# A change to a kernel

A Trainium2 kernel in Tile. Each change is traced through the code before it is run; then its result is given, and at the end why.

## The inputs

From the reference program:

~~~python
D_MODEL = 1024
BATCH = 1
SEQ = 256
DEPTH = 2
DEC_BATCH = 1
DEC_SEQ = 1024
PAST_LEN = 128
N_MIXERS = 2
N_ATTN_LAYERS = (DEPTH + 1) // 2
N_CONV_LAYERS = DEPTH // 2
HEAD_DIM = 64
N_HEADS = D_MODEL // HEAD_DIM
N_KV_HEADS = 4
GROUP = N_HEADS // N_KV_HEADS
Q_DIM = N_HEADS * HEAD_DIM
KV_DIM = N_KV_HEADS * HEAD_DIM
QKV_DIM = Q_DIM + 2 * KV_DIM
Q_BLOCK = 128
GRID_W = 64
ROPE_AXIS_DIM = HEAD_DIM // 2
ROPE_THETA = 10000.0
CONV_WIDTH = 31
CONV_PAD = CONV_WIDTH // 2
FFN_DIM = ((8 * D_MODEL + 3 * 256 - 1) // (3 * 256)) * 256
RMS_EPS = 1e-6
LN_EPS = 1e-5
kernel_name = "hybrid_axial_gqa_conformer_encoder"
_first_inputs = setup_inputs
_narrow_inputs = setup_inputs
~~~

The reference program's inputs, by name, type and shape:

~~~text
x_prompt: float32 [1, 256, 1024]
x_sample: float32 [1, 1024, 1024]
attn_norm_g: float32 [1, 1024]
w_qkv: float32 [1, 1024, 1536]
q_norm_g: float32 [1, 64]
k_norm_g: float32 [1, 64]
w_o: float32 [1, 1024, 1024]
conv_norm_g: float32 [1, 1024]
conv_w_in: float32 [1, 1024, 2048]
conv_b_in: float32 [1, 2048]
dw_w: float32 [1, 31, 1024]
dw_b: float32 [1, 1024]
conv_ln_g: float32 [1, 1024]
conv_ln_b: float32 [1, 1024]
conv_w_out: float32 [1, 1024, 1024]
conv_b_out: float32 [1, 1024]
ffn_norm_g: float32 [2, 1024]
w_gate: float32 [2, 1024, 2816]
w_up: float32 [2, 1024, 2816]
w_down: float32 [2, 2816, 1024]
final_norm_g: float32 [1024]
~~~

## The kernel

This version passes the check below. Parts that the changes do not touch are left out, as marked.

~~~python
from contextlib import ExitStack
import numpy as np
import concourse.bass as bass
import concourse.tile as tile
from concourse import mybir
from concourse.masks import make_identity
from concourse._compat import with_exitstack
F32 = mybir.dt.float32
F32R = mybir.dt.float32r
I32 = mybir.dt.int32
AF = mybir.ActivationFunctionType
ALU = mybir.AluOpType
AX = mybir.AxisListType
PSUM = bass.MemoryType.PSUM
DRAM = bass.MemoryType.DRAM
P = 128
D = 1024
NK = D // P
SP, SS = 256, 1024
T = SP + SS
NT = T // P
HD = 64
FF = 2816
CW = 31
PAD = CW // 2
RMS_EPS = 1e-6
LN_EPS = 1e-5
SLOT = 688
(R_CONV, R_F0, R_F1, R_DWB, R_LNG, R_LNB, R_BOUT, R_BA, R_BG, R_DW) = range(10)
NROW = R_DW + CW
class Half:
    def __init__(self, lo, hi):
        self.lo, self.hi = lo, hi
        self.len = hi - lo
        self.n = self.len // 2
        self.per = next(k for k in (3, 4) if self.n % k == 0 and self.n // k <= P)
        self.w = self.n // self.per
        self.nst = 2 * self.per
HA, HB = Half(0, 640), Half(640, 1280)
CA, CB = Half(0, 624), Half(624, 1280)
GAP = PAD + 1
WEIGHTS, RAW, THIRDS = 5, 4, 2
FOLLOW = 2
LAG = 7
EARLY = 2
AHEAD = 2
SLOTS, SQUARES, LOADS = 48, 3, 3
RATE, RATE0 = 5, 4
WAIT = 12
PE_ACT = {mybir.EngineType.PE, mybir.EngineType.Activation}
PE_DVE = {mybir.EngineType.PE, mybir.EngineType.DVE}
@with_exitstack
def trunk(ctx: ExitStack, tc: tile.TileContext, a: dict):
    nc = tc.nc
    V, S, PE, GP = nc.vector, nc.scalar, nc.tensor, nc.gpsimd
    dram = ctx.enter_context(tc.tile_pool(name="dram", bufs=1, space=DRAM))
    q_d = [dram.tile([T, D], F32, name=f"q_d{i}") for i in range(2)]
    o_d = dram.tile([D, T], F32, name="o_d")
    x_d = dram.tile([D, T], F32, name="x_d")
    u_d, c_d = (dram.tile([P, NK, SLOT], F32, name=name) for name in ("u_d", "c_d"))
    w7_d = {(m, f): dram.tile([P, 7, D], F32, name=f"w7_{m}_{f}") for m in ("w_gate", "w_up") for f in range(0, FF // P, 2)}
    const = ctx.enter_context(tc.tile_pool(name="const", bufs=1))
    small = ctx.enter_context(tc.tile_pool(name="small", bufs=4))
    wp = ctx.enter_context(tc.tile_pool(name="wp", bufs=1))
    ident = const.tile([P, P], F32, name="ident")
    make_identity(nc, ident)
    ident_r = const.tile([P, P], F32R, name="ident_r")
    V.tensor_copy(out=ident_r, in_=ident)
    mean_m = const.tile([P, P], F32, name="mean_m")
    GP.memset(mean_m, 1.0 / D)
    ones = const.tile([P, 1], F32, name="ones")
    GP.memset(ones, 1.0)
    cols = const.tile([P, NK, NROW], F32, name="cols")
    def col(ct, r):
        return cols[:, ct, r:r + 1]
    def rsqrt(*args):
        for r in rsqrt_steps(*args):
            pass
        return r
    def rsqrt_steps(v, shape, scale, eps):
        rows = shape[0]
        w = small.tile([P, 8], F32, name="rs_w")[:rows, :shape[1]]
        V.tensor_scalar(out=w, in0=v, scalar1=scale, scalar2=eps, op0=ALU.mult, op1=ALU.add)
        r = small.tile([P, 8], F32, name="rs_r", bufs=5)[:rows, :shape[1]]
        yield r
        for _ in newton(w, r, *(small.tile([P, 8], dt, name=f"rs_{n}")[:rows, :shape[1]]
                                for n, dt in (("i", I32), ("y", I32), ("t", F32)))):
            yield r
        return r
# ... lines 90 to 96 left out
        for _ in range(3):
# ... lines 98 to 104 left out
    def split(dst_h, dst_l, src):
        S.copy(out=dst_h, in_=src)
        V.tensor_tensor(out=dst_l, in0=src, in1=dst_h.bitcast(F32), op=ALU.subtract)
    def split_scaled(dst_h, dst_l, src, g):
        S.activation(out=dst_h, in_=src, func=AF.Copy, scale=g)
        V.scalar_tensor_tensor(out=dst_l, in0=src, scalar=g, in1=dst_h.bitcast(F32), op0=ALU.mult, op1=ALU.subtract)
    def weights(src, g=None, room=None):
        raw = wp.tile([P, D], F32, tag="raw", bufs=RAW, name="raw")
        nk = src.shape[1]
        nc.sync.dma_start(raw.rearrange("p (k c) -> p k c", k=nk), src)
        pool, tag, bufs = room or (wp, "hl", WEIGHTS)
        hl = pool.tile([P, 2, D], F32R, tag=tag, bufs=bufs, name="hl")
        if g is None:
            split(hl[:, 0, :], hl[:, 1, :], raw)
        for k in range(nk if g is not None else 0):
            c = slice(k * D // nk, (k + 1) * D // nk)
            split_scaled(hl[:, 0, c], hl[:, 1, c], raw[:, c], g[:, k:k + 1])
        return hl
    def seven(src1, src2, keep=None):
        q = D // 2
        def parts(raw, at_k):
            n = 2 if at_k < 6 else 1
            if n == 2:
                hl = wp.tile([P, 2, D], F32R, tag="hl", bufs=WEIGHTS, name="hl")
            else:
                hl = hp.tile([P, 2, q], F32R, tag="h3", bufs=THIRDS, name="h3")
            flat = hl.rearrange("p h c -> p (h c)").bitcast(F32)
            if src1 is None:
                nc.sync.dma_start(flat, keep.rearrange("p n c -> p (n c)")[:, at_k * D:(at_k + n) * D])
                return hl
            split(hl[:, 0, :], hl[:, 1, :], raw)
            if keep is not None:
                nc.sync.dma_start(keep.rearrange("p n c -> p (n c)")[:, at_k * D:(at_k + n) * D], flat)
            return hl
        if src1 is None:
            t1, t3, t2, t4 = (parts(None, k) for k in (0, 2, 4, 6))
        else:
            a, b = (wp.tile([P, D], F32, tag="raw", bufs=RAW, name="raw") for _ in range(2))
# ... lines 143 to 145 left out
            third = hp.tile([P, q], F32, tag="third", bufs=THIRDS, name="third")
# ... lines 147 to 150 left out
            t3, t2, t4 = parts(a, 2), parts(b, 4), parts(third, 6)
        places = {1: (t1, 0), 2: (t1, q), 3: (t3, q), 4: (t2, q), 5: (t2, 0), 6: (t3, 0), 7: (t4, 0)}
        def of(i):
            t, c0 = places[i]
            return [(t[:, 0, c:c + P], t[:, 1, c:c + P]) for c in range(c0, c0 + q, P)]
        return of
    def x_rows(t):
        return a["x_prompt"][0, t * P:(t + 1) * P] if t < SP // P else a["x_sample"][0, t * P - SP:(t + 1) * P - SP]
    kvp = tc.alloc_tile_pool(name="kvp", bufs=1, side="right")
    k_h = kvp.tile([P, 4, T], F32R, name="k_h")
    k_l = kvp.tile([P, 4, T], F32R, name="k_l")
    v_hl = kvp.tile([P, NT, 4, 2, HD], F32R, name="v_hl")
    r_q = [[kvp.tile([P, NT // 2, 8], F32, name=f"r_q{cg}{b}") for b in range(2)] for cg in range(2)]
    pools = {}
    units = []
    js = [4, 5, 6, 7, 0, 1, 2, 3]
    for j in js:
        units.append((j, 0, 2, 0, 2, None))
        units += [(j, 2, 4, 2, 8, h) for h in range(2)]
    units += [(j, 6, 4, 2, 8, h) for j in js for h in range(2)]
    q2s, early = {}, []
    o_a, w_a = [], []
    def load_q(j, qt0, nq):
        if "at" in pools:
            q = pools["at"].tile([P, 4, 2, P], F32R, tag="q", bufs=3, name="q")
        else:
            first = wp.tile([P, 2, D], F32R, tag="hl", bufs=WEIGHTS, name="qs").rearrange("p h c -> p (h c)")
            q = first[:, :D].rearrange("p (n h c) -> p n h c", n=4, h=2)
            for h in range(2):
                q2s[j, qt0, h] = first[:, D + h * 512:D + (h + 1) * 512]
        src = q_d[j // 4][qt0 * P:(qt0 + nq) * P, j % 4 * 2 * P:(j % 4 + 1) * 2 * P]
        nc.sync.dma_start(q[:, :nq].rearrange("p n h c -> p n (h c)").bitcast(F32),
                          src.rearrange("(n p) c -> p n c", p=P))
        q2s[j, qt0] = q
    def turn_q(j, qt0, nq, h):
        w = nq * P
        q = q2s[j, qt0]
        pool, tag = pools["t"]
        ps = pool.tile([P, 512], F32R, tag=tag, name="trq")
        for i in range(nq):
            PE.transpose(ps[:, i * P:(i + 1) * P], q[:, i, h, :], ident_r)
        q2 = q2s.get((j, qt0, h))
        if q2 is None:
            q2 = pools["at"].tile([P, 512], F32R, tag=f"q2{h}", bufs=2, name=f"q2{h}")
        S.copy(out=q2[:, :w], in_=ps[:, :w].bitcast(F32))
        q2s[j, qt0, h] = q2
    class Unit:
        def __init__(self, spec):
            self.j, self.qt0, self.nq, self.kt0, self.nk, self.h = spec
            self.g = self.j // 2
            self.w = self.nk * P
            self.s, self.nm, self.l, self.p, self.pt = {}, {}, {}, {}, {}
            self.o = None
            heads = (0, 1) if self.h is None else (self.h,)
            tiles = [(h, i) for h in heads for i in range(self.nq)]
            per = 1024 // self.w
            self.tiles = [tiles[i:i + per] for i in range(0, len(tiles), per)]
        def score(self, n, midway):
            s = pools["s"].tile([P, 1024], F32, tag="s", name="s")
            runs = [(h, i, m * self.w + c, c) for m, (h, i) in enumerate(self.tiles[n])
                    for c in range(0, self.w, 512)]
            e = min(self.w, 512)
            for r, (h, i, at_c, c) in enumerate(runs):
                if 2 * r == len(runs):
                    midway()
                for part, kk in enumerate((k_h, k_l)):
                    PE.matmul(s[:, at_c:at_c + e], q2s[self.j, self.qt0, h][:, i * P:(i + 1) * P],
                              kk[:, self.g, self.kt0 * P + c:self.kt0 * P + c + e], start=part == 0, stop=part == 1)
            self.s[n] = s
        def peak(self, n):
            nm = small.tile([P, 4], F32, name="nm")
            s = self.s[n]
            for k, (h, i) in enumerate(self.tiles[n]):
                b, i = divmod(self.qt0 + i, NT // 2)
                head = self.j % 4 * 2 + h
                c = slice(k * self.w, (k + 1) * self.w)
                V.tensor_scalar(out=s[:, c], in0=s[:, c], scalar1=r_q[self.j // 4][b][:, i, head:head + 1],
                                scalar2=None, op0=ALU.mult, op1=ALU.min, accum_out=nm[:, k:k + 1])
            self.nm[n] = nm
        def soft(self, n):
            m = len(self.tiles[n])
            s, nm = self.s.pop(n), self.nm.pop(n)
            if "at" in pools:
                p = pools["at"].tile([P, 1024], F32, tag="p", bufs=12, name="p")
            elif len(early) < RAW:
                p = wp.tile([P, D], F32, tag="raw", bufs=RAW, name="p")
                early.append(p)
            else:
                if len(early) == RAW:
                    early.append(wp.tile([P, 2, D], F32, tag="hl", bufs=WEIGHTS, name="p"))
                    p = early[-1][:, 0]
                else:
                    p = early[-1][:, 1]
                early.append(early[-1])
            l = small.tile([P, 4], F32, name="l")
            for i in range(m):
                c = slice(i * self.w, (i + 1) * self.w)
                S.activation(out=p[:, c], in_=s[:, c], func=AF.Exp, bias=nm[:, i:i + 1], scale=-1.0,
                             accum_out=l[:, i:i + 1])
            self.l[n] = (p, l)
        def scale(self, n):
            m = len(self.tiles[n])
            p, l = self.l.pop(n)
            rl = small.tile([P, 4], F32, name="rl")
            V.reciprocal(out=rl[:, :m], in_=l[:, :m])
            for i in range(m):
                c = slice(i * self.w, (i + 1) * self.w)
                GP.tensor_scalar(out=p[:, c], in0=p[:, c], scalar1=rl[:, i:i + 1], scalar2=1.0, op0=ALU.mult,
                                 op1=ALU.mult)
                self.p[n * m + i] = p[:, c]
        def turn(self, kt):
            ps = pools["t"][0].tile([P, 512], F32, tag="pt", name="pt")
            for n in range(4):
                PE.transpose(ps[:, n * P:(n + 1) * P], self.p[n][:, kt * P:(kt + 1) * P], ident)
            ph = pools["at"].tile([P, 512], F32R, tag="ph", bufs=3, name="ph")
            pl = pools["at"].tile([P, 512], F32R, tag="pl", bufs=3, name="pl")
            split(ph, pl, ps)
            self.pt[kt] = (ph, pl)
        def values(self, kt):
            if kt == 0:
                self.o = pools["o"].tile([P, 512], F32, tag="o", name="o")
            vv = v_hl[:, self.kt0 + kt, self.g].rearrange("p l d -> p (l d)")
            ph, pl = self.pt.pop(kt)
            PE.matmul(self.o, vv, ph, start=kt == 0, stop=False)
            PE.matmul(self.o, vv, pl, start=False, stop=kt == self.nk - 1)
            if kt < self.nk - 1:
                return
            os_ = pools["at"].tile([P, 512], F32, tag="os", bufs=3, name="os")
            S.copy(out=os_, in_=self.o)
            lo = pools["at"].tile([HD, 512], F32, tag="lo", bufs=2, name="lo")
            nc.sync.dma_start(lo, os_[HD:, :])
            GP.tensor_tensor(out=lo, in0=os_[:HD, :], in1=lo, op=ALU.add)
            c0, w = self.qt0 * P, self.nq * P
            if self.h is None:
                nc.sync.dma_start(o_d[self.j * P:(self.j + 1) * P, c0:c0 + w].rearrange("(h d) t -> d h t", h=2),
                                  lo.rearrange("d (h t) -> d h t", h=2))
            else:
                r0 = self.j * P + self.h * HD
                nc.sync.dma_start(o_d[r0:r0 + HD, c0:c0 + w], lo)
    us = [Unit(u) for u in units]
    steps = [(u, kt) for u in us for kt in range(u.nk)]
    tiles = [(u, n) for u in us for n in range(len(u.tiles))]
    lead = 6 + LAG
    WAT = [len(steps) - 40 - i for i in range(2)]
    loads = {}
    for k, (u, n) in enumerate(tiles):
        if n == 0 and u.h in (None, 0):
            loads.setdefault(max(2 * k - lead - 6, -lead), []).append((load_q, u))
            for h in range(2):
                at_k = 2 * k - lead - 2 + (h * 2 * len(u.tiles) if u.h is not None else h)
                loads.setdefault(max(at_k, -lead), []).append((lambda j, q, n, h=h: turn_q(j, q, n, h), u))
    def attention():
        begin = loads[-lead]
        for what, u in begin:
            if what is load_q:
                what(u.j, u.qt0, u.nq)
        loads[-lead] = [e for e in begin if e[0] is not load_q]
        yield
        past = [None, None]
        for s in range(-lead, len(steps)):
            fresh = None
            def queries():
                for what, u in loads.pop(s, ()):
                    what(u.j, u.qt0, u.nq)
            if s < 0:
                queries()
            if (s + lead) % 2 == 0 and (s + lead) // 2 < len(tiles):
                u, n = fresh = tiles[(s + lead) // 2]
                u.score(n, queries)
                u.peak(n)
            queries()
            if 0 <= s + AHEAD < len(steps):
                u, kt = steps[s + AHEAD]
                u.turn(kt)
            if past[1] is not None:
                past[1][0].soft(past[1][1])
            if past[0] is not None:
                past[0][0].scale(past[0][1])
            past = [past[1], fresh]
            if s >= 0:
                u, kt = steps[s]
                u.values(kt)
                if s >= LAG:
                    next(pools["late"], None)
                if (u.qt0, kt, u.j, u.h) == (6, 7, js[0], 1):
                    for k in range(NK):
                        if k % 3 == 0:
                            o_a.append(wp.tile([P, 3, 640], F32, tag="hl", bufs=WEIGHTS, name="o_a"))
                        nc.sync.dma_start(o_a[-1][:, k % 3, :], o_d[k * P:(k + 1) * P, HA.lo:HA.hi])
                if s in WAT:
                    c = slice(len(w_a) * P, (len(w_a) + 1) * P)
                    w_a.append(weights(a["w_o"][0][:, c].rearrange("(k p) c -> p k c", p=P)))
            yield
    attend = attention()
    qt = tc.alloc_tile_pool(name="qt", bufs=2, space=PSUM, side="right")
    with tc.tile_pool(name="qa", bufs=1) as qa, tc.tile_pool(name="qm", bufs=4, space=PSUM) as qm, \
            tc.manual_schedule(engines=PE_ACT):
        rs = {}
        def load_x(t):
            x = qa.tile([P, D], F32, tag="x", bufs=2, name="x")
            (nc.sync if t < 2 else nc.gpsimd).dma_start(x, x_rows(t))
            return x
        def room():
            return qa.tile([P, 2, NK, P], F32R, tag="hn", bufs=5, name="hn")
        def prep(t, x=None, hl=None):
            x = load_x(t) if x is None else x
            ps = qt.tile([P, NK, P], F32, tag="tr", name="tr")
            for k in range(NK):
                PE.transpose(ps[:, k, :], x[:, k * P:(k + 1) * P], ident)
            hl = room() if hl is None else hl
            split(hl[:, 0], hl[:, 1], ps)
            ss = small.tile([P, 1], F32, name="ss")
            S.activation(out=x, in_=x, func=AF.Square, accum_out=ss)
            if t >= NT // 2:
                S.copy(out=x, in_=ps.rearrange("p k t -> p (k t)"))
                nc.scalar.dma_start(x_d[:, t * P:(t + 1) * P].rearrange("(k p) t -> p k t", p=P),
                                 x.rearrange("p (k t) -> p k t", k=NK))
            r = kvp.tile([P, 2], F32, tag="r", bufs=NT, name="r")
            V.tensor_copy(out=r[:, 0:1], in_=rsqrt(ss, (P, 1), 1.0 / D, RMS_EPS))
            V.scalar_tensor_tensor(out=r[:, 1:2], in0=r[:, 0:1], scalar=1.0 / HD, in1=r[:, 0:1], op0=ALU.mult,
                                   op1=ALU.mult)
            rs[t] = r
            return hl
        x0, h0 = load_x(0), room()
        grow = qa.tile([P, 512], F32, tag="t2", bufs=1, name="grow")[:NK, :P]
        nc.scalar.dma_start(grow, a["attn_norm_g"][0].rearrange("(k p) -> k p", p=P))
        g_ps = qt.tile([P, NK], F32, tag="tr", name="g_ps")
        PE.transpose(g_ps, grow, ident[:NK, :NK])
        g_col = qa.tile([P, NK], F32, name="g_col")
        S.copy(out=g_col, in_=g_ps)
        hns = [prep(0, x0, h0)]
        seq = [(0, 2), (0, 0), (0, 1), (1, 1), (1, 2), (1, 0)]
        use = [0, 4, 8, 8, 12, 16]
        blocks = [(cg, k2) for cg in (2, 0, 1, 2, 0) for k2 in range(NK // 2)]
        got = []
        def fetch(n):
            while len(got) < min(n, len(blocks)):
                cg, k2 = blocks[len(got)]
                src = a["w_qkv"][0, k2 * 256:(k2 + 1) * 256, cg * 512:(cg + 1) * 512]
                hl = weights(src.rearrange("(k p) c -> p k c", p=P), g_col[:, 2 * k2:2 * k2 + 2],
                             (qa, "hl2", 2) if len(got) % (WEIGHTS + 2) >= WEIGHTS else None)
                got.append(((hl[:, 0, :512], hl[:, 1, :512]), (hl[:, 0, 512:], hl[:, 1, 512:])))
        fetch(2)
        hns.append(prep(1))
        fetch(4)
        raws = qa.tile([P, 2, 8, HD], F32, tag="x", bufs=2, name="raws")
        ctab, stab = raws[:, 0], raws[:, 1]
        nc.scalar.dma_start(ctab, a["rope"][0].rearrange("(t p) d -> p t d", p=P))
        nc.scalar.dma_start(stab, a["rope"][1].rearrange("(t p) d -> p t d", p=P))
        def tables(name, scale):
            g = qa.tile([P, HD], F32, name=f"g_{name}")
            nc.scalar.dma_start(g, a[name][0:1, :].to_broadcast([P, HD]))
            if scale != 1.0:
                V.tensor_scalar(out=g, in0=g, scalar1=scale, scalar2=None, op0=ALU.mult)
            c = qa.tile([P, 8, HD], F32, name=f"c_{name}")
            s = qa.tile([P, 8, HD], F32, name=f"s_{name}")
            V.tensor_tensor(out=c, in0=ctab, in1=g.unsqueeze(1).to_broadcast([P, 8, HD]), op=ALU.mult)
            g4 = g.rearrange("p (x h f) -> p x h f", x=2, h=2)
            s4 = s.rearrange("p t (x h f) -> p t x h f", x=2, h=2)
            r4 = stab.rearrange("p t (x h f) -> p t x h f", x=2, h=2)
            for h in range(2):
                V.tensor_tensor(out=s4[:, :, :, h, :], in0=r4[:, :, :, h, :],
                                in1=g4[:, :, 1 - h, :].unsqueeze(1).to_broadcast([P, 8, 2, 16]), op=ALU.mult)
            return c, s
        def rope(ps, nh, t, tabs, ss, adder=GP):
            pt = t if t < SP // P else t - SP // P
            c, s = tabs
            w = nh * HD
            sq = qa.tile([P, 512], F32, tag="sq", bufs=1, name="sq")[:, :w]
            S.activation(out=sq, in_=ps, func=AF.Square)
            V.tensor_reduce(out=ss, in_=sq.rearrange("p (h d) -> p h d", d=HD), axis=AX.X, op=ALU.add)
            t1 = qa.tile([P, 512], F32, tag="t1", bufs=2, name="t1")[:, :w]
            V.tensor_tensor(out=t1.rearrange("p (h d) -> p h d", d=HD), in0=ps.rearrange("p (h d) -> p h d", d=HD),
                            in1=c[:, pt:pt + 1, :].to_broadcast([P, nh, HD]), op=ALU.mult)
            t2 = qa.tile([P, 512], F32, tag="t2", bufs=1, name="t2")[:, :w]
            t24 = t2.rearrange("p (n x h f) -> p n x h f", x=2, h=2, f=16)
            p4 = ps.rearrange("p (n x h f) -> p n x h f", x=2, h=2, f=16)
            s4 = s.rearrange("p t (x h f) -> p t x h f", x=2, h=2)
            for h in range(2):
                V.tensor_tensor(out=t24[:, :, :, h, :], in0=p4[:, :, :, 1 - h, :],
                                in1=s4[:, pt:pt + 1, :, h, :].to_broadcast([P, nh, 2, 16]), op=ALU.mult)
            adder.tensor_tensor(out=t1, in0=t1, in1=t2, op=ALU.add)
            return t1.rearrange("p (h d) -> p h d", d=HD)
        qtabs = tables("q_norm_g", 0.125)
        ktabs = tables("k_norm_g", 1.0)
        def project(hl, ws):
            ps = qm.tile([P, 512], F32, tag="mm", name="mm")
            for k in range(NK):
                wh, wl = ws[k]
                PE.matmul(ps, hl[:, 0, k, :], wh, start=k == 0, stop=False)
                PE.matmul(ps, hl[:, 0, k, :], wl, start=False, stop=False)
                PE.matmul(ps, hl[:, 1, k, :], wh, start=False, stop=k == NK - 1)
            return ps
        def columns():
            rows = wp.tile([P, D], F32, tag="raw", bufs=RAW, name="rows")
            for r, (name, i) in enumerate((("conv_norm_g", 0), ("ffn_norm_g", 0), ("ffn_norm_g", 1), ("dw_b", 0),
                                           ("conv_ln_g", 0), ("conv_ln_b", 0), ("conv_b_out", 0))):
                nc.sync.dma_start(rows[r:r + 1, :], a[name][i:i + 1, :])
            nc.sync.dma_start(rows[R_BA:R_BG + 1, :], a["conv_b_in"][0].rearrange("(r c) -> r c", c=D))
            nc.sync.dma_start(rows[R_DW:NROW, :], a["dw_w"][0])
            pc = qt.tile([P, NK, P], F32, tag="tr", name="pc")
            for ct in range(NK):
                PE.transpose(pc[:, ct, :NROW], rows[:NROW, ct * P:(ct + 1) * P], ident[:NROW, :NROW])
            S.copy(out=cols, in_=pc[:, :, :NROW])
        half = NT // 2
        sums = {}
        def finish(ps, t, cg):
            if cg < 2:
                b, i = divmod(t, half)
                if i == 0:
                    ending = (cg, b) == seq[-1][::-1]
                    sums[cg, b] = (kvp if ending else qa).tile([P, half, 8], F32, tag="sums", bufs=1 if ending else 2,
                                                               name="sums")
                ss = sums[cg, b][:, i]
                ending = (cg, b) == seq[-1][::-1]
                adder = V if ending and t == NT - 1 else GP
                qf = rope(ps, 8, t, qtabs, ss, adder)
                V.tensor_scalar(out=ss, in0=ss, scalar1=rs[t][:, 1:2], scalar2=RMS_EPS, op0=ALU.mult, op1=ALU.add)
                qs = qa.tile([P, 8, 2, HD], F32R, tag="qs", bufs=2, name="qs")
                def store():
                    S.copy(out=qs[:, :, 0, :], in_=qf)
                    adder.tensor_tensor(out=qs[:, :, 1, :], in0=qf, in1=qs[:, :, 0, :].bitcast(F32), op=ALU.subtract)
                    eng = nc.gpsimd if ending and t >= NT - 2 else nc.sync
                    eng.dma_start(q_d[cg][t * P:(t + 1) * P, :], qs.rearrange("p h l d -> p (h l d)").bitcast(F32))
                turns.append([1 if ending and i > 1 else FOLLOW, store])
                if i < half - 1:
                    return
                work = kvp.tile([P, 3, half, 8], F32, tag="work", bufs=1, name="work")
                def factors_q():
                    r = r_q[cg][b]
                    yield from newton(sums[cg, b], r, work[:, 0].bitcast(I32), work[:, 1].bitcast(I32), work[:, 2])
                    for k in range(half):
                        V.tensor_scalar(out=r[:, k], in0=r[:, k], scalar1=rs[b * half + k][:, 0:1], scalar2=-1.0,
                                        op0=ALU.mult, op1=ALU.mult)
                        yield
                if ending:
                    pools["late"] = factors_q()
                else:
                    for _ in factors_q():
                        pass
                return
            kd = qa.tile([P, 4, 2, HD], F32, tag="kd", bufs=1, name="kd")
            ss = small.tile([P, 8], F32, name="ssh")[:, :4]
            kf = rope(ps[:, :256], 4, t, ktabs, ss)
            r = rsqrt(ss, (P, 4), rs[t][:, 1:2], RMS_EPS)
            V.tensor_scalar(out=r, in0=r, scalar1=rs[t][:, 0:1], scalar2=None, op0=ALU.mult)
            for l in range(2):
                GP.tensor_tensor(out=kd[:, :, l, :], in0=kf, in1=r.unsqueeze(2).to_broadcast([P, 4, HD]), op=ALU.mult)
            pv = ps[:, 256:].rearrange("p (g d) -> p g d", d=HD)
            split_scaled(v_hl[:, t, :, 0, :], v_hl[:, t, :, 1, :], pv, rs[t][:, 0:1])
            def turn():
                pk = qm.tile([P, 4, P], F32, tag="mm", name="pk")
                for g in range(4):
                    PE.transpose(pk[:, g, :], kd[:, g].rearrange("p h d -> p (h d)"), ident)
                split(k_h[:, :, t * P:(t + 1) * P], k_l[:, :, t * P:(t + 1) * P], pk)
            turns.append([FOLLOW, turn])
        turns = []
        done = None
        def turn_due():
            for e in turns:
                e[0] -= 1
            while turns and turns[0][0] <= 0:
                turns.pop(0)[1]()
        for n, (b, cg) in enumerate(seq):
            for i in range(half):
                t = b * half + i
                if i == 0:
                    fetch(use[n] + 4)
                if (n, i) == (len(seq) - 1, 0):
                    qt.release()
                    pools["s"] = tc.alloc_tile_pool(name="as", bufs=2, reuse_waits="tile", space=PSUM, side="right")
                    pools["t"] = qm, "mm"
                ws = [w for pair in got[use[n]:use[n] + 4] for w in pair]
                now = (project(hns[t], ws), t, cg)
                if n == 0 and len(hns) < half:
                    hns.append(prep(len(hns)))
                if b == 0 and cg == 1:
                    hns.append(prep(half + i))
                turn_due()
                if (n, i) == (len(seq) - 3, 1):
                    columns()
                if done is not None:
                    finish(*done)
                done = now
                if n < len(seq) - 1 and i > 0:
                    fetch(min(use[n + 1] + i, use[n] + 7))
                if n == len(seq) - 1:
                    for _ in range(EARLY if i else 1):
                        next(attend)
        next(attend)
        finish(*done)
        next(attend)
        for _, turn in turns:
            turn()
        next(attend)
    with tc.tile_pool(name="at", bufs=1, reuse_waits="tile") as at, \
            tc.tile_pool(name="ap", bufs=2, reuse_waits="tile", space=PSUM) as ap_, \
            tc.tile_pool(name="ao", bufs=2, reuse_waits="tile", space=PSUM) as ao_, \
            tc.manual_schedule(engines=PE_DVE | PE_ACT):
        pools.update(at=at, o=ao_, t=(ap_, "pt"))
        for _ in attend:
            pass
    pools["s"].release()
    kvp.release()
    sp = ctx.enter_context(tc.tile_pool(name="sp", bufs=SLOTS, reuse_waits="tile"))
    pp = ctx.enter_context(tc.tile_pool(name="pp", bufs=4, reuse_waits="tile", space=PSUM))
    hp = ctx.enter_context(tc.tile_pool(name="hp", bufs=1, reuse_waits="tile"))
    def slot(name, dt=F32):
        return sp.tile([P, SLOT], dt, tag="s", name=name)
    def loaded(name):
        return sp.tile([P, SLOT], F32, tag="ld", bufs=LOADS, name=name)
    def acc(name):
        return pp.tile([P, 2, 512], F32, tag="acc", name=name)
    def two(t, half):
        return t[:, :half.len].rearrange("p (c n) -> p c n", c=2)
    def mm(ps, wcol, acts, n, first, last):
        nk = len(acts)
        for k in range(nk):
            wh, wl = wcol(k)
            h, l = acts[k]
            for wt, xs, end in ((wh, (h, l), False), (wl, (h,), True)):
                for xi, x in enumerate(xs):
                    for c in range(2):
                        PE.matmul(ps[:, c, :n], wt, x[:, c * n:(c + 1) * n],
                                  start=first and k == 0 and not end and xi == 0, stop=last and k == nk - 1 and end)
    def wkp(src, c0, ready=None):
        hl = ready or weights(src[:, c0:c0 + P].rearrange("(k p) c -> p k c", p=P))
        return lambda k: (hl[:, 0, k * P:(k + 1) * P], hl[:, 1, k * P:(k + 1) * P])
    def hl_pair(name):
        return slot(name + "h", F32R), slot(name + "l", F32R)
    class Total:
        def __init__(self, ln):
            self.ln, self.tot, self.count = ln, None, 0
        def add(self, x):
            self.count += 1
            new = sp.tile([P, SLOT], F32, tag="sq", bufs=SQUARES, name="sq")[:, :self.ln]
            S.activation(out=new, in_=x[:, :self.ln], func=AF.Square)
            if self.tot is None:
                self.tot = new
            else:
                eng = GP if self.count % 2 else V
                eng.tensor_tensor(out=self.tot, in0=self.tot, in1=new, op=ALU.add)
    def stats(xs, half, eps, box, wait=2):
        tot = Total(half.len)
        for x in xs:
            tot.add(x)
        for _ in range(wait):
            yield
        yield from factors(tot, half, eps, box)
    def factors(tot, half, eps, box):
        st = acc("st")[:, 0, :half.nst]
        for j in range(half.nst):
            PE.matmul(st[:half.w, j:j + 1], tot.tot[:, j * half.w:(j + 1) * half.w], ones, start=True, stop=True)
        box.append(rsqrt(st[:half.w, :], (half.w, half.nst), 1.0 / D, eps))
        yield
    def spread(r, half):
        bc = acc("bc")
        for j in range(half.nst):
            c, i = divmod(j, half.per)
            PE.matmul(bc[:, c, i * half.w:(i + 1) * half.w], r[:, j:j + 1].to_broadcast([half.w, P]),
                      ident[:half.w, :half.w], start=True, stop=True)
        return bc[:, :, :half.n]
    def norm(xs, half, row, out, box=None):
        if box is None:
            box = []
            yield from stats(xs, half, RMS_EPS, box)
            yield
        bc = spread(box[0], half)
        past = None
        for ct in range(NK + 1):
            now = None
            if ct < NK:
                f = slot("hf")
                V.scalar_tensor_tensor(out=two(f, half), in0=two(xs[ct], half), scalar=col(ct, row), in1=bc,
                                       op0=ALU.mult, op1=ALU.mult)
                h, l = hl_pair("hn")
                now = high(h[:, :half.len], l[:, :half.len], f[:, :half.len])
                out.append((h, l))
            if past is not None:
                past()
            past = now
            if ct < NK:
                yield
    def high(h, l, x):
        S.copy(out=h, in_=x)
        return lambda: V.tensor_tensor(out=l, in0=x, in1=h.bitcast(F32), op=ALU.subtract)
    def norm7(half, row, ops, load, box, later=None):
        n = half.n
        bc = spread(box[0], half)
        past = []
        for k in range(NK // 2):
            f = []
            for ct in (k, k + NK // 2):
                x = load(ct)
                f.append(slot("hf"))
                V.scalar_tensor_tensor(out=two(f[-1], half), in0=two(x, half), scalar=col(ct, row), in1=bc,
                                       op0=ALU.mult, op1=ALU.mult)
                yield
            for low in past:
                low()
            past = seven_right(f[0][:, :n], f[0][:, n:2 * n], f[1], n, ops, later)
            yield
        for low in past:
            low()
    def cut7(ops, n, pair, x):
        h, l = hl_pair("b")
        for i, c in zip(pair, (slice(0, n), slice(n, 2 * n))):
            ops[i].append((h[:, c], l[:, c]))
        return high(h[:, :2 * n], l[:, :2 * n], x[:, :2 * n])
    def seven_right(b11, b12, low, n, ops, later):
        b21, b22 = low[:, :n], low[:, n:2 * n]
        t12, t34 = slot("t12"), slot("t34")
        t1, t2, t3, t4 = t12[:, :n], t12[:, n:2 * n], t34[:, :n], t34[:, n:2 * n]
        V.tensor_tensor(out=t1, in0=b12, in1=b11, op=ALU.subtract)
        V.tensor_tensor(out=t2, in0=b22, in1=t1, op=ALU.subtract)
        p1 = slot("b1", F32R)
        ops[1].append((p1[:, :n], p1[:, n:2 * n]))
        lows = [high(p1[:, :n], p1[:, n:2 * n], b11), cut7(ops, n, (5, 6), t12)]
        V.tensor_tensor(out=t3, in0=b22, in1=b12, op=ALU.subtract)
        V.tensor_tensor(out=t4, in0=b21, in1=t2, op=ALU.subtract)
        for pair, x in (((7, 4), t34), ((2, 3), low)):
            if later is None:
                lows.append(cut7(ops, n, pair, x))
            else:
                later.append((pair, x))
        return lows
    def product(ps, left, right, first):
        for k, ((wh, wl), (h, l)) in enumerate(zip(left, right)):
            PE.matmul(ps, wh, h, start=first and k == 0, stop=False, skip_group_check=True)
            PE.matmul(ps, wh, l, start=False, stop=False, skip_group_check=True)
            PE.matmul(ps, wl, h, start=False, stop=k == len(right) - 1, skip_group_check=True)
    def two_blocks(layer, name, f, ops, n, load):
        keep = w7_d[name, f] if layer == 0 else None
        src = a[name][layer]
        left = seven(*(None if load else src[:, g * P:(g + 1) * P].rearrange("(k p) c -> p k c", p=P)
                       for g in (f, f + 1)), keep)
        y, z, v, x = (acc(name)[:, 0, :n] for name in "yzvx")
        r1, r2 = slot("r1"), slot("r2")
        c11, c12, c21, c22 = r1[:, :n], r1[:, n:2 * n], r2[:, :n], r2[:, n:2 * n]
# ... lines 690 to 705 left out
    def heads(half, out):
        for k in range(NK):
            if half is HA:
                o = o_a[k // 3][:, k % 3, :]
            else:
                o = loaded("o")[:, :half.len]
                nc.sync.dma_start(o, o_d[k * P:(k + 1) * P, half.lo:half.hi])
            h, l = hl_pair("o")
            split(h[:, :half.len], l[:, :half.len], o)
            out.append((h, l))
            yield
    def attn_out(half, os_, xs, each, cts=range(NK), halves=False):
        for ct in cts:
# ... lines 719 to 737 left out
            if half is HA:
                px = acc("px").rearrange("p c n -> p (c n)")
                for i in range(NT // 2):
                    PE.transpose(px[:, i * P:(i + 1) * P], xt[:, i, :], ident)
                S.copy(out=x[:, :half.len], in_=px[:, :half.len])
# ... lines 743 to 748 left out
    def ffn(layer, hn, xs, half, groups, closing=None, each=None, load=False):
# ... lines 750 to 767 left out
        def up2(f):
            gs = two_blocks(layer, "w_gate", f, hn, n, load)
            for g in gs:
                S.activation(out=g[:, :ln], in_=g[:, :ln], func=AF.Silu)
            yield False
            us = two_blocks(layer, "w_up", f, hn, n, load)
            for i, (g, u) in enumerate(zip(gs, us)):
                V.tensor_tensor(out=u[:, :ln], in0=u[:, :ln], in1=g[:, :ln], op=ALU.mult)
                h, l = hl_pair("h")
                split(h[:, :ln], l[:, :ln], u[:, :ln])
                hs[f + i] = h, l
            yield f + 1 == last
        def ups(fs):
            for f in fs:
                yield from up(f)
        def down(fs, seen):
            wd = [weights(a["w_down"][layer, f * P:(f + 1) * P, :].unsqueeze(1)) for f in fs]
            acts = [hs.pop(f) for f in fs]
            for ct in range(NK):
                pd = acc("pd")
                o = slice(ct * P, (ct + 1) * P)
                mm(pd, lambda k: (wd[k][:, 0, o], wd[k][:, 1, o]), acts, n, True, True)
                V.tensor_tensor(out=two(xs[ct], half), in0=pd[:, :, :n], in1=two(xs[ct], half), op=ALU.add)
                if each is not None and fs[-1] == last:
                    each(ct)
                if ct % 2:
                    yield seen
        hs = {}
        prev = None
        for fs in groups:
            ending = fs[-1] == last
            if paired:
                g = up2(fs[0])
                yield next(g)
                if ending:
                    yield from g
# ... lines 804 to 806 left out
            else:
                early = fs if closing is not None and ending else fs[:1]
                yield from ups(early)
                if prev is not None:
                    yield from down(prev, len(early) == len(fs) and ending)
                yield from ups(fs[len(early):])
            prev = fs
# ... lines 814 to 817 left out
    def spill(xs, half):
        for ct in range(NK):
            put(ct, xs[ct], half)
    def put(ct, x, half):
        nc.scalar.dma_start(x_d[ct * P:(ct + 1) * P, half.lo:half.hi], x[:, :half.len])
    def taken(half):
        tot = Total(half.len)
        def take(ct, x):
            tot.add(x)
            put(ct, x, half)
        return tot, take
    def stored(half):
        def load(ct):
            x = loaded("xb")
            nc.sync.dma_start(x[:, :half.len], x_d[ct * P:(ct + 1) * P, half.lo:half.hi])
            return x
        return load
    def sevens():
        return {i: [] for i in range(1, 8)}
    def pause(steps):
        for _ in range(steps):
            yield
    def first(*steps):
        for g in steps:
            yield from g
    halo = hp.tile([P, NK, 2 * PAD + 1], F32, name="halo")
    def conv_in(hn, half, us):
        at_a = half is HA
        cuts = ((0, SP), (SP, half.len)) if at_a else ((0, half.n), (half.n, half.len))
        for ct in range(NK):
# ... lines 848 to 857 left out
            for part in range(2):
                w = wkp(a["conv_w_in"][0], part * D + ct * P)
                ps = acc("ci")
                for k in range(NK):
                    wh, wl = w(k)
                    h, l = hn[k]
                    for wt, xx, end in ((wh, (h, l), False), (wl, (h,), True)):
                        for xi, x in enumerate(xx):
                            for c, (lo, hi) in enumerate(cuts):
                                PE.matmul(ps[:, c, :hi - lo], wt, x[:, lo:hi],
                                          start=k == 0 and not end and xi == 0, stop=k == NK - 1 and end)
                out.append(ps)
                if part == 0:
# ... lines 871 to 884 left out
    def shelved(ct, ln, tile=None):
        if tile is not None:
            nc.gpsimd.dma_start(c_d[:, ct, :ln], tile[:, :ln])
            return tile
        c = loaded("c")
        nc.sync.dma_start(c[:, :ln], c_d[:, ct, :ln])
        return c
    def conv_mid(us, ln, box):
        grid = Half(0, ln)
        tot = None
        for ct in range(NK):
# ... lines 896 to 905 left out
            if tot is None:
                tot = sp.tile([P, SLOT], F32, tag="sq", bufs=SQUARES, name="tot")
# ... lines 908 to 911 left out
        for _ in range(WAIT):
# ... lines 913 to 925 left out
        for _ in range(WAIT):
# ... lines 927 to 946 left out
    def conv_out(ys, half, xs):
        for ct in range(NK):
            old = loaded("old")
            nc.sync.dma_start(old[:, :half.len], x_d[ct * P:(ct + 1) * P, half.lo:half.hi])
            w = wkp(a["conv_w_out"][0], ct * P)
            ps = acc("co")
            mm(ps, w, ys, half.n, True, True)
            x = slot("x")
            V.scalar_tensor_tensor(out=two(x, half), in0=ps[:, :, :half.n], scalar=col(ct, R_BOUT), in1=two(old, half),
                                   op0=ALU.add, op1=ALU.add)
            xs.append(x)
            yield
    gf = hp.tile([P, D], F32, tag="row", name="gf")
    nc.scalar.dma_start(gf, a["final_norm_g"].unsqueeze(0).to_broadcast([P, D]))
    def final(tot, half):
# ... lines 962 to 965 left out
        def load(j):
            got = []
            for c in range(0, NK, NK // 2):
                x = loaded("xf")[:, :NK // 2 * w].rearrange("p (k t) -> p k t", t=w)
                nc.sync.dma_start(x, x_d[c * P:(c + NK // 2) * P, half.lo + j * w:half.lo + (j + 1) * w]
                                  .rearrange("(k p) t -> p k t", p=P))
                got.append(x)
            return got
        xs = load(0)
        yield
        for j in range(half.nst):
# ... lines 977 to 981 left out
            lo, hi = half.lo + j * w, half.lo + (j + 1) * w
            m = min(max(SP, lo), hi)
            for c in (slice(0, 512), slice(512, D)):
                y = sp.tile([P, SLOT], F32, tag="sq", bufs=SQUARES, name="yo")[:, :512]
# ... lines 986 to 992 left out
    def close(layer, rest, xs, half):
# ... lines 994 to 996 left out
        def turn(lo, hi):
            w = hi - lo
            ps = acc("fo").rearrange("p c n -> p (c n)")[:w]
            for ct in range(NK):
                PE.transpose(ps[:, ct * P:(ct + 1) * P], xs[ct][:, lo:hi], ident)
            ss = small.tile([P, 8], F32, name="ssh")
            for k, cc in enumerate(cs):
                S.activation(out=slot("sq")[:w, :512], in_=ps[:, cc], func=AF.Square, accum_out=ss[:w, k:k + 1])
            return finish(ps, ss, lo, hi)
        def finish(ps, ss, lo, hi):
            w = hi - lo
            V.tensor_tensor(out=ss[:w, 0:1], in0=ss[:w, 0:1], in1=ss[:w, 1:2], op=ALU.add)
            yield
            r = yield from rsqrt_steps(ss[:w, 0:1], (w, 1), 1.0 / D, RMS_EPS)
            for cc in cs:
                y = slot("yo")[:w, :512]
                V.scalar_tensor_tensor(out=y, in0=ps[:, cc], scalar=r, in1=gf[:w, cc], op0=ALU.mult, op1=ALU.mult)
                nc.sync.dma_start(a["y_sample"][0, half.lo + lo - SP:half.lo + hi - SP, cc], y)
                yield
        def advance(steps):
            while running and steps:
                g = running.pop(0)
                if next(g, running) is not running:
                    running.append(g)
                steps -= 1
        running, tiles = [], []
        for c in range(2):
            t = slice(c * n, (c + 1) * n)
            for ct in range(NK):
                o = slice(ct * P, (ct + 1) * P)
                pd = acc("pd")[:, 0, :n]
                for k, (_, (h, l)) in enumerate(rest):
                    for p, x in ((0, h), (0, l), (1, h)):
                        PE.matmul(pd, wd[k][:, p, o], x[:, t], start=k == 0 and p == 0 and x is h,
                                  stop=k == len(rest) - 1 and p == 1)
                if ct % 2 == 1 and tiles:
                    running.append(turn(*tiles.pop(0)))
                V.tensor_tensor(out=xs[ct][:, t], in0=pd, in1=xs[ct][:, t], op=ALU.add)
                if ct > 2:
# ... lines 1036 to 1039 left out
        for lo, hi in tiles:
            running.append(turn(lo, hi))
            advance(3)
        advance(1000)
    def groups(*sizes):
        out, f = [], 0
        for s in sizes:
            out.append(list(range(f, f + s)))
            f += s
        return out
    def both(a, b, rate):
        for _ in a:
            for _ in range(rate):
                next(b, None)
            yield
        while True:
            for _ in range(rate):
                next(b, None)
            yield
    def drive(main, bg=None, rate=1, early=None, rate0=1, finish=True):
        for seen in main:
            if early is not None and not seen:
                for _ in range(rate0):
                    next(early, None)
                continue
            for _ in early or ():
                pass
            for _ in range(rate if bg is not None else 0):
                next(bg, None)
        if finish:
            for _ in bg or ():
# ... lines 1071 to 1083 left out
        def ending(ct):
            take_a(ct, xa[ct])
            if ct == NK - 3:
                c = slice(5 * P, 6 * P)
                w_a.append(weights(a["w_o"][0][:, c].rearrange("(k p) c -> p k c", p=P)))
# ... lines 1089 to 1121 left out
def rope_tables():
    t = np.arange(SS)
    inv = (10000.0 ** (-np.arange(0, 32, 2, dtype=np.float32) / np.float32(32))).astype(np.float32)
    c, s = [], []
    for pos in (t // 64, t % 64):
        ang = pos.astype(np.float32)[:, None] * inv[None, :]
        cc, ss = np.cos(ang), np.sin(ang)
        c += [cc, cc]
        s += [-ss, ss]
    return np.ascontiguousarray(np.stack([np.concatenate(c, 1), np.concatenate(s, 1)]).astype(np.float32))
_INS = ["x_prompt", "x_sample", "attn_norm_g", "w_qkv", "q_norm_g", "k_norm_g", "w_o", "conv_norm_g", "conv_w_in",
        "conv_b_in", "dw_w", "dw_b", "conv_ln_g", "conv_ln_b", "conv_w_out", "conv_b_out", "ffn_norm_g", "w_gate",
        "w_up", "w_down", "final_norm_g"]
_OUTS = [("y_prompt", (1, SP, D)), ("y_sample", (1, SS, D))]
def kernel(**inputs):
# ... lines 1137 to 1140 left out
    for name in _INS:
        arr = np.ascontiguousarray(inputs[name])
        arrays[f"in_{name}_dram"] = arr
        aps[name] = nc.dram_tensor(f"in_{name}_dram", arr.shape, mybir.dt.from_np(arr.dtype), kind="ExternalInput").ap()
    tab = rope_tables()
    arrays["in_rope_dram"] = tab
    aps["rope"] = nc.dram_tensor("in_rope_dram", tab.shape, F32, kind="ExternalInput").ap()
    for i, (name, shape) in enumerate(_OUTS):
        aps[name] = nc.dram_tensor(f"out_{i}_dram", shape, F32, kind="ExternalOutput").ap()
# ... lines 1150 to 1154 left out
~~~

## The check

Each version is built for the chip and then run in the instruction-level simulator with its race detector on. The run must end, and the outputs must be finite and agree with the reference within bounds. A version can fail by a data race, a semaphore race, a deadlock, NaN or inf, wrong values, a read of memory that it has not written, or a refusal by the build. The simulator fills memory that was never written with NaN and refuses most reads of bytes that still belong to an earlier tile. Tile gives a tile its slot at its first write; tiles of one tag take their slots in the order in which the code first writes them, while other ready work may be reordered; a deadlock over slots is found when the kernel is built.

## Change 1, to the kernel above

~~~diff
--- before.py
+++ after.py
@@ -298,6 +298,8 @@
             loads.setdefault(max(2 * k - lead - 6, -lead), []).append((load_q, u))
             for h in range(2):
                 at_k = 2 * k - lead - 2 + (h * 2 * len(u.tiles) if u.h is not None else h)
+                if at_k < 0 and h == 1:
+                    at_k = min(at_k, -lead + 6)
                 loads.setdefault(max(at_k, -lead), []).append((lambda j, q, n, h=h: turn_q(j, q, n, h), u))
     def attention():
         begin = loads[-lead]
@@ -521,6 +523,9 @@
                     pools["s"] = tc.alloc_tile_pool(name="as", bufs=2, reuse_waits="tile", space=PSUM, side="right")
                     pools["t"] = qm, "mm"
                 ws = [w for pair in got[use[n]:use[n] + 4] for w in pair]
+                if n == len(seq) - 1:
+                    for _ in range(EARLY if i else 1):
+                        next(attend)
                 now = (project(hns[t], ws), t, cg)
                 if n == 0 and len(hns) < half:
                     hns.append(prep(len(hns)))
@@ -534,9 +539,6 @@
                 done = now
                 if n < len(seq) - 1 and i > 0:
                     fetch(min(use[n + 1] + i, use[n] + 7))
-                if n == len(seq) - 1:
-                    for _ in range(EARLY if i else 1):
-                        next(attend)
         next(attend)
         finish(*done)
         next(attend)
~~~

### Trace

1. Hunk by hunk. Hunk 1: in the `loads` table, an h=1 `turn_q` with negative `at_k` is capped at -lead+6 = -7; it touches `q2s`, the "mm" PSUM tag and the "hl" tile that holds q. Hunk 2: in the last `seq` entry the `next(attend)` calls move ahead of `project`, and so ahead of `turn_due()` and `finish(*done)`; it touches "mm", the "as" scores, `k_h`/`k_l`, "hl" and "raw". Hunk 3: it removes the same calls from the loop's end, with counts unchanged.

2. Hunk 1 by numbers. LAG = 7, so lead = 13. The first unit has w = 256 and per = 4, giving one tile (k=0). Units (4,2,4,2,8,h) have w = 1024 and per = 1, giving k = 1..4 and 5..8. For k=0, h=1, at_k = 0-13-2+1 = -14; min(-14,-7) stays -14 and is stored at -13. For k=1, h=1, at_k = 2-15+8 = -5 becomes -7. For k=9, at_k = 18-15+1 = 4, untouched. Only one turn moves, from -5 to -7.

3. Does the moved turn have its input? `load_q` for k=1 sits at max(2-19,-13) = -13, and `begin` issues it in the first `next`. The h=1 score starts at k=5, step -3, so the result is still ready earlier than needed. At s=-7, (s+lead) = 6 is even; `queries` runs at `midway()` or after the score. `loads.pop(s, ())` finds the entry either way. Hunk 1 closes there.

4. Hunk 2, steps per iteration. half = 5, EARLY = 2. At i=0 one `next` does only the `load_q` calls. At i=1 s = -13 and -12; at i=2 s = -11 and -10; at i=3 -9 and -8; at i=4 -7 and -6. The three trailing calls give -5, -4 and -3.

5. Are the q rows in DRAM at i=0? j=4 reads `q_d[1]`, rows of tiles 0..5. These come from seq entries (0,1) and (1,1), n = 2 and 3. Their `store` turns have FOLLOW = 2 and ran during n=3 and n=4. The load's writers precede it in program order.

6. "hl" slots: fetch(20) precedes the move. Blocks 16, 17, 18 use "hl" (16%7 = 2, 3, 4) and 19 uses "hl2". The two `qs` tiles take the slots of blocks 14 and 15, last read by n=4's project. No cycle arises there.

7. "mm" has four slots. At i=1 the moved calls issue three `trq` tiles while project 0's result is still held. Each is freed by the `S.copy` directly behind it, and Tile allocates from the free slots, so the held result does not have to be freed first.

8. Which keys do the scores read? At s=-13, tiles[0] has kt0=0, w=256: key tiles 0 and 1, written in n=0. At s=-11, (s+lead)//2 = 1, tiles[1]: kt0=2, w=1024. `kk[:, self.g, self.kt0 * P + c:self.kt0 * P + c + e]` reads columns 256..768 and then 768..1280, the second being key tiles 6..9.

9. Who writes key tile 9? Only `split(k_h[:, :, t * P:(t + 1) * P], k_l[...], pk)` inside `turn()`, appended by `finish` with FOLLOW = 2. Seq entry n=4 is (1,2); its t=9 is projected at n=4, i=4, and `finish(*done)` for it runs at n=5, i=0, after that iteration's `turn_due()`. The counter goes 2 to 1 at n=5, i=1, and to 0 at n=5, i=2, where the turn runs. (For t=8 it runs at i=1, for t=7 at i=0.)

10. Order at i=2. Before the change: project, `turn_due()` with t=9's turn, finish, then s=-11. After it: s=-11 first, then project, then `turn_due()`. The score matmul therefore reads columns 1152..1280 of `k_h` and `k_l` before the code contains any write of them. Does Tile repair this? It derives dependencies from the traced accesses in order, so the later split becomes a write after this read, not its producer. PE is also in manual schedule, so the score is not deferred behind the later transpose.

11. Could those bytes hold something valid? `k_h` is a single kvp tile allocated once, and no memset or other writer of columns 1152..1280 is printed. The bytes are unwritten, NaN in the simulator.

12. Remaining places: "as" scores keep their order among themselves, and `q2s` keys are set before use. Part of `newton` is left out, but it does not bear on `k_h`.

13. Weighing: hunk 1 is harmless. Hunk 2 puts the first long score ahead of the write of the last key tile, certain on every schedule. The forecast is a read of never-written memory at s=-11, with NaN ranked behind the read.

Verdict before the run: it reads memory that it has not written, or goes out of bounds (chance of passing: 4 in 100).

### Result

The version read memory that it had not written, or went out of bounds.

~~~text
RuntimeError: Attempt to read data for sbuf tensor k_h_109 (id: 11) accessed memory that's partially uninitialized
~~~

## Trying a fix

Steps 9 and 10 found it: the message's partially uninitialized `k_h_109` (id 11) is `k_h`, whose columns 1152..1280 are unwritten at s=-11. The repair must run tile 9's turn before the moved `next(attend)`; placing `turn_due()` first keeps attention ahead of `project`.

~~~diff
--- before.py
+++ after.py
@@ -525,4 +525,5 @@
                 ws = [w for pair in got[use[n]:use[n] + 4] for w in pair]
                 if n == len(seq) - 1:
+                    turn_due()
                     for _ in range(EARLY if i else 1):
                         next(attend)
@@ -532,5 +533,6 @@
                 if b == 0 and cg == 1:
                     hns.append(prep(half + i))
-                turn_due()
+                if n < len(seq) - 1:
+                    turn_due()
                 if (n, i) == (len(seq) - 3, 1):
                     columns()
~~~

Key tile 8 is turned at i=1 and tile 9 at i=2, both before s=-11 reads `k_h` and `k_l`. The counters still fall once per iteration. One projection result at a time awaits `finish` across these calls, so the four "mm" slots should suffice. The single `kd` buffer is released earlier, not later. The remaining risk is a slot cycle from the new PE and ACT order; nothing printed closes one. Chance of passing: 88 in 100.

The patched version passed the check.

The run confirms that draining `turn_due()` before the moved calls ends the refused read, and that the feared slot cycle does not arise; the patched version was not run on a chip. The patch cures the fault and keeps attention ahead of `project`. It gives up the projection that stood ahead of every due turn in the last entry, the query stores included, although only key tile 9's turn needed to move.

## Why change 1 failed

The check refuses most reads of bytes that have not been written, the score matmul's here included. Tile derives dependencies from the accesses in the order of the code, so a writer traced after its reader is no producer for it. The passing kernel made the attention calls at the end of the trip, behind `turn_due()`, and that order alone protected the last key tile. By the code a chip would be harmed too: the matmul consumes whatever those bytes hold, so that score tile is wrong (not run).

The trace in hindsight. The forecast was right. Steps 8 to 10 decided it, and their counts hold.

Step 3 is false in "`queries` runs at `midway()` or after the score": s=-7 is negative, so `if s < 0: queries()` runs it before the score, and `loads.pop` leaves nothing for later. Its conclusion stands.

Step 5 is false in "ran during n=3 and n=4": t=0 finishes at n=2, i=1 and is stored at n=2, i=3, and t=5 is stored at n=3, i=3, so the stores ran in n=2 and n=3. The rows are still written in time.

The result settles that nothing else fills all of the columns that the score reads first. Step 12 left `newton` unseen, which did not matter. The patched version passed with hunk 1 in place and the attention calls still ahead of `project`, so no second fault was hidden behind the first.

To carry over. When a consumer generator is advanced earlier in a loop trip, count for each of its reads the trip in which every deferred writer of those bytes, such as one queued with a countdown, actually runs. That trip must come before the reader's, or, where the two share a trip, the writer must come first within it.
